# A change to a kernel

A Trainium2 kernel in Tile. Each change is traced through the code before it is run; then its result is given, and at the end why.

## The inputs

From the reference program:

~~~python
D_MODEL = 2048
BATCH = 1
SEQ = 256
DEPTH = 1
CHUNK = 64
MEM_LEN = 256
D_MIX = D_MODEL
D_POOL = D_MIX // 2
POOL_WINDOWS = (2, 4, 8, 16)
N_POOL_GROUPS = len(POOL_WINDOWS)
POOL_GROUP = D_POOL // N_POOL_GROUPS
D_GLA = D_MIX - D_POOL
GLA_HEADS = 4
GLA_DV = D_GLA // GLA_HEADS
GLA_DK = GLA_DV // 2
D_GLA_K = GLA_HEADS * GLA_DK
GLA_GATE_RANK = 16
GLA_GATE_TEMP = 16.0
XATTN_HEADS = 4
XATTN_HEAD_DIM = D_MODEL // XATTN_HEADS
D_FF = ((8 * D_MODEL // 3 + 255) // 256) * 256
RMS_EPS = 1e-6
IN_SPLITS = (D_POOL,
             D_POOL + D_GLA_K,
             D_POOL + 2 * D_GLA_K,
             D_POOL + 2 * D_GLA_K + D_GLA,
             D_POOL + 2 * D_GLA_K + 2 * D_GLA)
IN_COLS = D_POOL + 2 * D_GLA_K + 2 * D_GLA + GLA_GATE_RANK
kernel_name = "hymba_pool_gla_macaron_memxattn"
_drawn_inputs = setup_inputs
def setup_inputs(seed: int = 0) -> dict:
    key = jax.random.key(seed)
    ks = jax.random.split(key, 32)
    def dense(k, shape, fan_in):
        return jax.random.normal(k, shape, jnp.float32) * (fan_in ** -0.5)
    def gain(k, shape):
        return 1.0 + 0.02 * jax.random.normal(k, shape, jnp.float32)
    L = DEPTH
    return {
        "x": jax.random.normal(ks[0], (BATCH, SEQ, D_MODEL), jnp.float32),
        "mem": jax.random.normal(ks[1], (BATCH, MEM_LEN, D_MODEL), jnp.float32),
        "ffn1_norm": gain(ks[2], (L, D_MODEL)),
        "ffn1_w_gate": dense(ks[3], (L, D_MODEL, D_FF), D_MODEL),
        "ffn1_w_up": dense(ks[4], (L, D_MODEL, D_FF), D_MODEL),
        "ffn1_w_down": dense(ks[5], (L, D_FF, D_MODEL), D_FF),
        "mix_norm": gain(ks[6], (L, D_MODEL)),
        "w_in": dense(ks[7], (L, D_MODEL, IN_COLS), D_MODEL),
        "pool_w": dense(ks[8], (L, N_POOL_GROUPS, POOL_GROUP, POOL_GROUP), POOL_GROUP),
        "pool_scale": 1.0 + 0.1 * jax.random.normal(ks[9], (L, D_POOL), jnp.float32),
        "gla_w_a2": dense(ks[10], (L, GLA_GATE_RANK, D_GLA_K), GLA_GATE_RANK),
        "gla_b_a": 0.1 * jax.random.normal(ks[11], (L, D_GLA_K), jnp.float32),
        "gla_head_norm": gain(ks[12], (L, D_GLA)),
        "w_out": dense(ks[13], (L, D_MIX, D_MODEL), D_MIX),
        "xattn_norm": gain(ks[14], (L, D_MODEL)),
        "mem_norm": gain(ks[15], (L, D_MODEL)),
        "xattn_w_q": dense(ks[16], (L, D_MODEL, D_MODEL), D_MODEL),
        "xattn_w_kv": dense(ks[17], (L, D_MODEL, 2 * D_MODEL), D_MODEL),
        "xattn_w_o": dense(ks[18], (L, D_MODEL, D_MODEL), D_MODEL),
        "ffn2_norm": gain(ks[19], (L, D_MODEL)),
        "ffn2_w_gate": dense(ks[20], (L, D_MODEL, D_FF), D_MODEL),
        "ffn2_w_up": dense(ks[21], (L, D_MODEL, D_FF), D_MODEL),
        "ffn2_w_down": dense(ks[22], (L, D_FF, D_MODEL), D_FF),
        "final_norm": gain(ks[23], (D_MODEL,)),
    }
def setup_inputs(seed=0):
    import zlib
    import numpy as np
    out = dict(_drawn_inputs(seed))
    spreads = {}
    factors = {'ffn1_norm': 5.649,
     'mix_norm': 3.272,
     'gla_b_a': 3.692,
     'gla_head_norm': 8.0,
     'xattn_norm': 8.0,
     'mem_norm': 8.0,
     'ffn2_norm': 21.445,
     'final_norm': 8.263}
    for name, (base, spread) in spreads.items():
        noise = np.random.default_rng([zlib.crc32(name.encode()), seed]).standard_normal(out[name].shape)
        drawn = base * np.exp(spread * noise) if base else spread * noise
        out[name] = __import__('jax').numpy.asarray(drawn.astype(out[name].dtype))
    for name, factor in factors.items():
        out[name] = (out[name] * factor).astype(out[name].dtype)
    return out
~~~

## The kernel

This version passes the check below. Parts that the changes do not touch are left out, as marked.

~~~python
from contextlib import ExitStack
import concourse.bass as bass
import concourse.tile as tile
from concourse import mybir
from concourse.masks import make_identity
F32 = mybir.dt.float32
F32R = mybir.dt.float32r
AF = mybir.ActivationFunctionType
ALU = mybir.AluOpType
AX = mybir.AxisListType
PSUM = bass.MemoryType.PSUM
P = 128
D = 2048
S = 256
M = 256
FF = 5632
KT = D // P
NB = 512
CH = 64
H = 4
DK = 128
DV = 256
EPS = 1e-6
XHD = D // H
# ... lines 25 to 27 left out
class Stream:
# ... lines 29 to 31 left out
    def __init__(self):
        self.items = []
        self.units = []
        self.pending = []
        self.behind = set()
# ... lines 37 to 40 left out
    def op(self, f, after=0):
        self.pending.append((after, f))
        self._flush()
    def unit(self, load, f, split=None):
        self.items.append((len(self.units), f))
        self.units.append((load, split))
        self.pending = [(n - 1, h) for n, h in self.pending]
        self._flush()
    def clump_behind(self, at):
        return at + 1 < len(self.items) and getattr(self.items[at + 1][1], "clump", False)
    def emit(self, load, split):
        done, w, late = -1, {}, []
        for at, (u, f) in enumerate(self.items):
            if u is None:
# ... lines 55 to 60 left out
            while done < until:
                done += 1
                shared = done == until and self.clump_behind(at)
# ... lines 64 to 76 left out
def build(ctx, tc, I, out):
    nc = tc.nc
    st = Stream()
    head = ctx.enter_context(tc.tile_pool(name="head", bufs=1))
    main = ctx.enter_context(tc.tile_pool(name="main", bufs=1))
    wpool = ctx.enter_context(tc.tile_pool(name="wpool", bufs=1))
# ... lines 83 to 86 left out
    def open_scope(name, shared=None):
        def f():
            scope["shared"] = shared or {}
            scope["stack"] = ExitStack()
            scope["pool"] = scope["stack"].enter_context(
                tc.tile_pool(name=name, bufs=1, reuse_waits="tile")
            )
        return f
# ... lines 95 to 106 left out
        return psum.tile([P, 2, NB], F32, tag="ps", name=name)
# ... lines 108 to 118 left out
    def whole_lines(pool, shape, dt, tag, name, bufs=1):
# ... lines 120 to 138 left out
    Rcol = ctl("Rcol", [P, 2])
# ... lines 140 to 145 left out
    xs = main.tile([P, KT, 2, S], F32R, tag="xs", name="xs")
    ys = main.tile([P, KT, 2, S], F32R, tag="ys", name="ys")
# ... lines 148 to 154 left out
        ps = ptile(uid("pwarm"))
# ... lines 156 to 172 left out
    def diagonal(col):
        d = scope["pool"].tile([P, P], F32, tag="diag", name=uid("diag"), bufs=4)
        nc.vector.tensor_scalar_mul(d, ident, col)
# ... lines 176 to 178 left out
    def split_scaled(dst, kt, src, scale):
        hi = nc.scalar.activation(dst[:, kt, 0, :], src, AF.Copy, scale=scale)
        return hi, low_scaled(dst, kt, src, scale)
    def low_scaled(dst, kt, src, scale):
        return nc.vector.scalar_tensor_tensor(
            out=dst[:, kt, 1, :], in0=src, scalar=scale, in1=f32(dst[:, kt, 0, :]),
            op0=ALU.mult, op1=ALU.subtract,
        )
    def split_four(dst, kt, v, gain):
        for j in range(4):
            hi = nc.scalar.activation(
                dst[:, kt + j, 0, :], v[:, j, :], AF.Copy, scale=gcol(gain + kt + j)
# ... lines 191 to 204 left out
    def among_weights(f):
        scalar, vector = behind_weights(f)
        latest["vector"] = vector
        if scalar is not None:
            latest["scalar"] = scalar
# ... lines 210 to 224 left out
    def finish_norm(n, spread_too=True):
        nc.vector.tensor_reduce(out=sums, in_=ss[:, :, :n], axis=AX.X, op=ALU.add)
        done = rsqrt(Rcol, sums, D, 2)
        if spread_too:
            diag["R"] = [diagonal(Rcol[:, t : t + 1]) for t in range(2)]
        return done
    def spread_norm():
        ps = ptile(uid("ps"))
# ... lines 233 to 236 left out
    def joined(ps, dst, scale=None, first=False):
# ... lines 238 to 242 left out
        if scale is not None:
            nc.vector.tensor_tensor(out=dst, in0=dst, in1=bc(scale), op=ALU.mult)
    def block_a(srcs, act, evict, delays=(0, 1)):
        n_k = 4 * len(srcs)
        held = {}
        def unit(gi):
            def fn(wh, wl):
                if gi == 0:
                    held["ps"] = [ptile(uid("pa")) for _ in range(2)]
                wh, wl = (w.rearrange("p (k n) -> p k n", n=NB) for w in (wh, wl))
                for kk in range(4):
                    k = 4 * gi + kk
                    last = k == n_k - 1
                    a = act[:, k]
                    for n in range(4):
                        ps = held["ps"][n // 2][:, n % 2, :]
                        cols = slice(n * P, (n + 1) * P)
                        parts = [(ps, wh[:, kk, cols], a.rearrange("p a b -> p (a b)")),
                                 (ps[:, S:], wl[:, kk, cols], a[:, 0, :])]
                        if last:
                            parts.reverse()
                        for i, (o, w, x) in enumerate(parts):
                            nc.tensor.matmul(
                                o, w, x, start=k == 0 and i == 0, stop=last and i == 1
                            )
            return fn
        for gi, src in enumerate(srcs):
            st.unit(src, unit(gi))
        for p in range(2):
            st.op(lambda p=p: evict(p, held["ps"][p]), delays[p])
    def products(ps, act, k, h, wh, wl, first, last):
        tok = slice(h * P, (h + 1) * P)
        parts = [(act[:, k, 0, tok], wh), (act[:, k, 0, tok], wl), (act[:, k, 1, tok], wh)]
        for i, (a, w) in enumerate(parts):
            nc.tensor.matmul(ps, a, w, start=first and i == 0, stop=last and i == 2)
    def block_t(srcs, act, evict, delays=(0, 0), amid=None):
        n_k = 2 * len(srcs)
        held = {}
        def unit(gi):
            def fn(wh, wl):
                if gi == 0:
                    held["ps"] = [ptile(uid("pt")) for _ in range(2)]
                wh, wl = (w.rearrange("p (k j n) -> p k j n", j=2, n=NB) for w in (wh, wl))
                quarters = [(j, kk) for j in range(2) for kk in range(2)]
                if amid is not None and gi == 0:
                    quarters.sort(key=lambda q: q[1])
                for n, (j, kk) in enumerate(quarters):
                    if amid is not None and n == (1 if gi else 3):
                        amid(gi)
                    k = 2 * gi + kk
                    for h in range(2):
                        products(held["ps"][j][:, h, :], act, k, h, wh[:, kk, j], wl[:, kk, j],
                                 k == 0, k == n_k - 1)
            return fn
        for gi, src in enumerate(srcs):
            st.unit(src, unit(gi))
        for j in range(2):
            st.op(lambda j=j: evict(j, held["ps"][j]), delays[j])
# ... lines 301 to 313 stand in the diff
                t = t[:, : held * 2 * n * P].rearrange("p (g a n s) -> p g a n s", a=2, n=n, s=P)
                self.where.update({i + k: t[:, k] for k in range(held)})
            own = self.where[i]
            a, k = jtile(), slice(2 * g, 2 * g + 2)
            nc.vector.tensor_tensor(
                out=a.rearrange("p (k s) -> p k s", k=2), in0=f32(act[:, k, 0, :]),
                in1=f32(act[:, k, 1, :]), op=ALU.add,
            )
            a = a.rearrange("p (n s) -> p n s", n=4)
            p11, p21, p12, p22 = (a[:, m] for m in range(4))
            nc.vector.tensor_tensor(out=p11, in0=p11, in1=p21, op=ALU.subtract)
            nc.vector.tensor_tensor(out=p21, in0=p22, in1=p21, op=ALU.subtract)
            nc.vector.scalar_tensor_tensor(
                out=p22, in0=p11, scalar=-1.0, in1=p22, op0=ALU.mult, op1=ALU.subtract
            )
            added = nc.vector.tensor_tensor(out=p12, in0=p12, in1=p22, op=ALU.add)
            split(own[:, 0], own[:, 1], a[:, 4 - n :])
            if self.over:
                split(act[:, 2 * g, 0, P:], act[:, 2 * g, 1, P:], p11)
            return None, added
        def parts(self, g):
            i, n = self.pairs.index(g), 3 if self.over else 4
            t = [[self.where[i][:, p, m] for p in range(2)] for m in range(n)]
            return [[self.act[:, 2 * g, p, P:] for p in range(2)]] + t if self.over else t
    SHARE = 768
    def low_parts(lo, src, hi, shared):
        n = lo.shape[1] - (SHARE if shared else 0)
        in_turn("vector", lambda: nc.vector.tensor_tensor(
            out=lo[:, :n], in0=src[:, :n], in1=f32(hi[:, :n]), op=ALU.subtract
        ))
        if shared:
            rest = nc.gpsimd.tensor_tensor(
                out=lo[:, n:], in0=src[:, n:], in1=f32(hi[:, n:]), op=ALU.subtract
            )
# ... lines 348 to 355 left out
    def split_seven(u, raw, shared):
        t = shared_tile("T", 4 * NB, F32, f"T{u}", 1)
# ... lines 358 to 363 left out
        rh, rl = (shared_tile(n, 3 * NB, F32R, f"{n}{u}", 2) for n in ("xh", "xl"))
# ... lines 365 to 394 left out
    def block_s(srcs, act, sums, order, evict, merge=None, sevens=None, late=0, home=parts_tile,
                more=False):
        sevens = [g for g in order if g in (sevens or sums.pairs)]
        held, seen = {"banks": {}}, set()
# ... lines 399 to 439 left out
        def combine():
            e = held["e"] = home()
# ... lines 442 to 448 left out
            if merge is not None:
                merge(e[:, 2:4], e[:, 0:2])
            return None, last
        def join(j):
            if merge is not None:
                evict(j, held["ps"][j])
                return
            e = held["e"][:, 0:2] if j else held["e"][:, 2:4]
            among_weights(lambda: (None, nc.vector.tensor_tensor(
                out=e, in0=held["ps"][j], in1=e, op=ALU.add if j else ALU.subtract
            )))
            evict(j, e)
        for g in order:
            if g in sevens:
                st.unit(srcs[g], unit_s(g), split_seven)
                if g == sevens[-1]:
                    st.op(combine if merge else clump(lambda: among_weights(combine)), late)
            else:
                st.unit(srcs[g], unit_p(g))
# ... lines 468 to 470 left out
    def block_b(srcs, act, evict, delay=0):
        n_k = 4 * len(srcs)
        held = {}
        def unit(gi):
            def fn(wh, wl):
                if gi == 0:
                    held["ps"] = ptile(uid("pb"))
                wh, wl = (w.rearrange("p (k n) -> p k n", n=NB) for w in (wh, wl))
                for kk in range(4):
                    k = 4 * gi + kk
                    for h in range(2):
                        products(held["ps"][:, h, :], act, k, h, wh[:, kk], wl[:, kk],
                                 k == 0, k == n_k - 1)
            return fn
        for gi, src in enumerate(srcs):
            st.unit(src, unit(gi))
        st.op(lambda: evict(held["ps"]), delay)
# ... lines 488 to 491 left out
    def wblock(w, n0, k0=0, nk=KT):
        def src(k):
            return lambda raw: wload(raw.rearrange("p (k n) -> p k n", n=NB), w, k, 4, n0)
        return [src(k0 + k) for k in range(0, nk, 4)]
    loaded = []
    def wwide(w, n0, k0=0, nk=KT):
        def src(k):
            def load(raw):
                raw = raw.rearrange("p (k n) -> p k n", n=2 * NB)
                if len(loaded) < 3:
                    for kk in range(2):
                        parts = (0, NB) if not loaded else (0,)
                        for c in parts:
                            n = 2 * NB // len(parts)
                            wload(raw[:, kk : kk + 1, c : c + n], w, k + kk, 1, n0 + c, n)
                else:
                    wload(raw, w, k, 2, n0, 2 * NB)
                next(first_loads, None)
                loaded.append(1)
            return load
        return [src(k0 + k) for k in range(0, nk, 2)]
# ... lines 513 to 520 left out
    def gain_columns(names, queue):
# ... lines 522 to 524 left out
        for name, at, n in names:
            queue.dma_start(t[at : at + n, :], I[name].rearrange("o (k p) -> (o k) p", p=P))
    def turn_gains(lo, hi):
        ps = ptile(uid("pgain"))
# ... lines 529 to 537 left out
    def load_x(c):
# ... lines 539 to 541 left out
        at = (c % 4) * S
        nc.sync.dma_start(
            xrows[b][:, :, at : at + S],
# ... lines 545 to 554 left out
    def x_chunk(c):
# ... lines 556 to 562 left out
        for j in range(2):
            rows["parts", c, j] = split_scaled(xs, k + j, v[:, j, :], gcol(G_FFN1 + k + j))
# ... lines 565 to 579 left out
    def fetch_x(b, src=None):
        t = x_tile(b)
        for h in range(2):
            rows_h = slice(h * P, (h + 1) * P)
            nc.sync.dma_start(
                t[:, h], X[b][rows_h, :] if src is None else src[rows_h, b * 2 * NB : (b + 1) * 2 * NB]
# ... lines 586 to 589 left out
    def residual(scale, b, last=1):
        def evict(j, ps):
            x = x_cols((2 * b + j) * NB, NB)
            nc.vector.scalar_tensor_tensor(
                out=x, in0=ps, scalar=scale, in1=x, op0=ALU.mult, op1=ALU.add
            )
            if j == last:
                store_x(b)
        return evict
    def early_parts(scale, b):
        def merge(minus, plus):
            for j, e, s in ((1, plus, scale), (0, minus, -scale)):
# ... lines 602 to 614 left out
    def fold(c, gain):
# ... lines 616 to 622 left out
        def parts():
            return split_four(xs, 4 * c, v, gain)
        among_weights(parts) if c >= 2 else parts()
# ... lines 626 to 628 left out
    class IntoX:
        def __init__(self, pairs, after, orders, sevens, over=True, room=2, folds=(1, 1, 1, 1)):
            self.sums, self.folds = Sums("ye", ys, pairs, over, room), folds
            self.after, self.orders, self.sevens = after, orders, sevens
        def make_sums(self, after=None):
            for g, n in zip(self.sums.pairs, after or self.after):
                st.op(lambda g=g: among_weights(lambda: self.sums.make(g)), n)
    WHOLE = IntoX((0, 4), (2, 5), ((1, 2, 3, 5, 0, 6, 4, 7), (1, 2, 0, 3, 4, 5, 6, 7)),
                  ((0, 4), (0, 4)))
    OUTPUT = IntoX((0, 4, 6), (0, 4, 9), ((1, 2, 3, 5, 0, 6, 4, 7), (1, 2, 0, 3, 4, 5, 6, 7)),
                   ((0, 4), (0, 4, 6)), room=3, folds=(1, 1, 2, 2))
    REST = IntoX((0,), (2,), ((1, 2, 3, 4, 0, 5), None), ((0,), ()), False)
    END = IntoX((0,), None, None, None)
    def into_x(w, act, scale, gain=None, k0=0, nk=KT, spread_too=True, src=None, way=OUTPUT):
        for b in range(2):
            st.op(lambda b=b: fetch_x(b, src), 2)
            cols = wwide(w, b * 2 * NB, k0, nk)
            if way.sevens[b]:
                block_s(cols, act, way.sums, way.orders[b], residual(scale, b, 0),
                        early_parts(scale, b), way.sevens[b])
            else:
                block_t(cols, act, residual(scale, b))
            if gain is not None:
                for j in range(2):
                    st.op(lambda c=2 * b + j: fold(c, gain), way.folds[2 * b + j])
        if gain is not None:
# ... lines 655 to 660 left out
    def ffn(wg, wu, wd, down, amid=None, end=None):
        gate = {}
        x_sums = Sums("xe", xs, PAIRS, True, 4)
# ... lines 664 to 666 left out
        def ev_gate(j, c, fresh):
# ... lines 668 to 671 left out
            for h in range(2):
                nc.scalar.activation(g[:, h, :], c[:, h, :], AF.Silu, scale=Rcol[:, h : h + 1])
        def late_up(held, j, c):
            behind_weights(lambda: ev_up(j, c, held))
        def ev_up(j, c, held=gate):
            g = held[j]
            for h in range(2):
                nc.vector.scalar_tensor_tensor(
                    out=g[:, h, :], in0=c[:, h, :], scalar=Rcol[:, h : h + 1], in1=g[:, h, :],
                    op0=ALU.mult, op1=ALU.mult,
                )
        def turn(g, k, queued=False):
            v = rows_turned(g)
            parts = lambda: split(ys[:, k : k + 4, 0, :], ys[:, k : k + 4, 1, :], v)
            among_weights(parts) if queued else parts()
        for i, g in enumerate(PAIRS):
            st.op(lambda g=g: among_weights(lambda: x_sums.make(g)), (2, 4, 6, 8)[i])
        for lo, n in FF_PARTS:
            whole = n == KT // 4
            for b in range(0, n - 1, 2):
                n0 = (lo + b) * NB
                if lo == b == 0:
                    block_t(wwide(wg, n0), xs, lambda j, ps: ev_gate(j, ps, 1), amid=amid)
                else:
                    block_s(wwide(wg, n0), xs, x_sums, ORDER, lambda j, c: ev_gate(j, c, 0))
# ... lines 697 to 700 left out
                block_s(wwide(wu, n0), xs, x_sums, ORDER, up.__setitem__, late=1)
# ... lines 702 to 704 left out
                          0 if into_down else 3)
                wait = 1 if into_down else CLEAR
                for j in range(2):
                    st.op(lambda j=j, b=b, held=held, queued=not into_down: turn(
                        held[j], 4 * (b + j), queued), wait)
            if lo + n == FF // NB and end is not None:
                end.make_sums((7,))
            if n % 2:
                def both(j, c):
                    if j:
                        ev_gate(1, c, 0)
                        gate[0] = gate[1]
                    else:
                        ev_up(0, c)
                block_s(wtwo(wu, wg, (lo + n - 1) * NB), xs, x_sums, ORDER, both)
                st.op(lambda n=n: turn(gate[0], 4 * (n - 1)), 1)
            down(wd, 4 * lo, 4 * n, lo + n == FF // NB, WHOLE if whole else end or REST)
    st.op(lambda: spare_transposes(12))
    st.op(lambda: turn_gains(0, G_MIX))
    st.op(lambda: x_chunk(0))
    st.op(lambda: spare_transposes(4))
    for c in range(8):
        st.op(lambda c=c: x_squares(c), min(c + 1, 6))
    def first_factor():
        nc.scalar.activation(chain[:, 1, 0:2], invc[:, 0:2], AF.Sqrt)
        done = finish_norm(8, False)
        return nc.scalar.activation(sums, Rcol, AF.Silu), done
    st.op(lambda: among_weights(first_factor), 6)
    st.op(more_gains, 14)
    st.op(lambda: turn_gains(G_MIX, G_END), 35)
    def down_first(wd, k0, nk, last, way):
        way.make_sums()
        into_x(wd, ys, 0.5, G_MIX if last else None, k0, nk, src=None if k0 else I["x"][0],
               way=way)
# ... lines 739 to 745 stand in the diff
        t = whole_lines(scope["pool"], shape, F32, tag or name, uid(name), bufs)
        mix[name] = t
        return t
    def mixer_constants():
        keep = mt("keep", [P, S])
        nc.gpsimd.memset(keep, 1.0)
        for c in range(S // CH):
            nc.gpsimd.memset(keep[:, c * CH : c * CH + 1], 0.0)
        wa2 = mt("wa2", [32, H * DK])
        for i in range(2):
            nc.sync.dma_start(wa2[16 * i : 16 * i + 16, :], I["gla_w_a2"][0])
    st.op(mixer_constants, 2)
    def m4():
        return scope["pool"].tile([P, 2 * 2 * (S + PAD)], F32, tag="m4", name=uid("m4"), bufs=3)
    def as_pad(t):
        return t[:, : 2 * (S + PAD)].rearrange("p (a b) -> p a b", a=2)
    def as_four(t):
        return t[:, : 4 * S].rearrange("p (a b) -> p a b", a=4)
    def ev_pool(b):
        def evict(p, ps):
            g = 2 * b + p
            w = WINDOWS[g]
            u, s0, s1 = (as_pad(m4()) for _ in range(3))
            L = S + PAD
            nc.gpsimd.memset(u[:, :, :PAD], 0.0)
            joined(ps, u[:, :, PAD:], rows["R"])
            src, dst, other, n = u, s0, s1, 1
            while n < w:
                lo = 2 * n - 1
                nc.vector.tensor_tensor(
                    out=dst[:, :, lo:L], in0=src[:, :, lo:L], in1=src[:, :, lo - n : L - n], op=ALU.add
                )
                src, dst, other, n = dst, other, dst, 2 * n
            nc.vector.scalar_tensor_tensor(
                out=src[:, :, PAD : PAD + w - 1], in0=src[:, :, PAD : PAD + w - 1], scalar=float(w),
                in1=bc(invc[:, : w - 1]), op0=ALU.mult, op1=ALU.mult,
            )
            nc.vector.scalar_tensor_tensor(
                out=src[:, :, PAD:], in0=src[:, :, PAD:], scalar=1.0 / w, in1=u[:, :, PAD:],
                op0=ALU.mult, op1=ALU.subtract,
            )
            split_pair(ys, 8 + 2 * g, src[:, :, PAD:])
        return evict
    def load_pool(raw):
# ... lines 790 to 793 left out
    def pool_unit(wh, wl):
        wh, wl = (w.rearrange("p (g t d) -> p g t d", g=4, t=2) for w in (wh, wl))
        for g in range(4):
# ... lines 797 to 799 left out
            for dt in range(2):
                parts = [(w, ct, a) for ct in range(2) for w, a in ((wh, 0), (wl, 0), (wh, 1))]
                for n, (w, ct, a) in enumerate(parts):
                    nc.tensor.matmul(
                        ps[:, dt, :], w[:, g, ct, dt * P : (dt + 1) * P],
                        ys[:, 8 + 2 * g + ct, a, :], start=n == 0, stop=n == 5,
                    )
            mix["pp", g] = ps
    def pool_out(g):
        for dt in range(2):
            split_scaled(ys, 2 * g + dt, mix["pp", g][:, dt, :], gcol(G_PS + 2 * g + dt))
    def load_a(raw):
        nc.sync.dma_start(
            raw[:, : KT * 16].rearrange("p (k c) -> p k c", c=16),
            w_in[:, 8 * NB :].rearrange("(k p) c -> p k c", p=P),
# ... lines 815 to 820 left out
    def a_unit(w):
        ps = mix["pa"] = ptile(uid("pa"))
        w = w.rearrange("p (k c) -> p k c", c=P)
        for k in range(KT):
            nc.tensor.matmul(
                ps[:, 0, :], w[:, k, :], xs[:, k].rearrange("p a b -> p (a b)"),
                start=k == 0, stop=k == KT - 1,
            )
    def ev_a():
        ps = mix["pa"]
        c = ctile()
        t = mt("aT", [32, S])
# ... lines 833 to 835 left out
    def decay():
        v = four(ptile(uid("pz")))
        for h in range(H):
            nc.tensor.matmul(
                v[:, h, :], mix["wa2"][:, h * DK : (h + 1) * DK], mix["aT"], start=True, stop=True
            )
        z, e, cum = (as_four(m4()) for _ in range(3))
        for h in range(H):
            nc.scalar.activation(z[:, h, :], v[:, h, :], AF.Identity, bias=gcol(G_BA + h))
        nc.scalar.activation(e, z, AF.Abs)
        nc.scalar.activation(e, e, AF.Exp, scale=-1.0)
# ... lines 847 to 850 left out
        for h in range(H):
            nc.vector.tensor_tensor_scan(
                out=cum[:, h, :], data0=mix["keep"], data1=z[:, h, :], initial=0.0,
                op0=ALU.mult, op1=ALU.add,
            )
        ends = cum.rearrange("p h (c t) -> p (h c) t", t=CH)[:, :, CH - 1 : CH]
        E = mt("E", [P, 4 * 4])
        nc.scalar.activation(E, ends.rearrange("p a b -> p (a b)"), AF.Exp, scale=1.0 / 16)
        nc.vector.tensor_tensor(
            out=e.rearrange("p h (c t) -> p (h c) t", t=CH),
            in0=ends.to_broadcast([P, 16, CH]),
            in1=cum.rearrange("p h (c t) -> p (h c) t", t=CH), op=ALU.subtract,
        )
        nc.scalar.activation(e, e, AF.Exp, scale=1.0 / 16)
        nc.gpsimd.tensor_tensor(out=e, in0=e, in1=bc(rows["R"], H), op=ALU.mult)
        mix["e"] = e
        Ev = E.rearrange("p (h c) -> p h c", c=4)
        F = mt("F", [P, 3, 4])
        nc.vector.tensor_tensor(out=F[:, 0, :], in0=Ev[:, :, 1], in1=Ev[:, :, 2], op=ALU.mult)
        nc.vector.tensor_tensor(out=F[:, 1, :], in0=Ev[:, :, 2], in1=Ev[:, :, 3], op=ALU.mult)
        nc.vector.tensor_tensor(out=F[:, 2, :], in0=F[:, 0, :], in1=Ev[:, :, 3], op=ALU.mult)
    def ev_q(p, ps):
        if p == 0:
            mt("q", [P, H, S])
        q = mix["q"][:, 2 * p : 2 * p + 2, :]
        joined(ps, q)
        nc.vector.scalar_tensor_tensor(
            out=q, in0=q, scalar=DK ** -0.5, in1=bc(rows["R"]), op0=ALU.mult, op1=ALU.mult
        )
    def ev_k(p, ps):
        if p == 0:
            mt("k", [P, H, S])
        k = mix["k"][:, 2 * p : 2 * p + 2, :]
        joined(ps, k)
        nc.vector.tensor_tensor(out=k, in0=k, in1=mix["e"][:, 2 * p : 2 * p + 2, :], op=ALU.mult)
    block_a(wblock(w_in, 0), xs, ev_pool(0))
    block_a(wblock(w_in, NB), xs, ev_pool(1))
    st.unit(load_a, a_unit, split_a)
# ... lines 889 to 910 stand in the diff
        f = lambda i: F[:, i, h : h + 1]
        QD = m4()
        at = (0, 3 * CH, 5 * CH)
        factors = {(0, 1): e(1), (0, 2): f(0), (0, 3): f(2), (1, 2): e(2), (1, 3): f(1), (2, 3): e(3)}
        for j in range(3):
            nc.scalar.copy(QD[:, at[j] + j * CH : at[j] + (j + 1) * CH], q[:, j * CH : (j + 1) * CH])
            for c in range(j + 1, 4):
                nc.vector.tensor_scalar_mul(
                    QD[:, at[j] + c * CH : at[j] + (c + 1) * CH], q[:, c * CH : (c + 1) * CH],
                    factors[j, c],
                )
        ps = ptile(uid("pq"))
        for j in range(4):
            part = slice((j % 2) * CH, (j % 2 + 1) * CH)
            rhs = QD[:, at[j] + j * CH : at[j] + S] if j < 3 else q[:, 3 * CH :]
            nc.tensor.matmul(
                ps[part, j // 2, j * CH : S], kd[:, j * CH : (j + 1) * CH], rhs, start=True, stop=True
            )
        s = mix["ST"]
        for j in range(4):
# ... lines 931 to 945 stand in the diff
        q = mix["osq", h] = ttile()
        nc.scalar.activation(q, po[:, :, :S], AF.Square)
        i = h % 2
        nc.vector.tensor_copy(mix["oz", h // 2][:, 2 * i : 2 * i + 2, :], po[:, :, :S])
    def head_squares(h):
        sq = mix["osq", h]
        nc.vector.tensor_tensor(out=sq[:, 0, :], in0=sq[:, 0, :], in1=sq[:, 1, :], op=ALU.add)
    def head_norms(b):
        pn = ptile(uid("pn"))
        for i in range(2):
            sq = mix["osq", 2 * b + i]
            for t in range(2):
                nc.tensor.matmul(
                    pn[:, 0, 2 * i + t : 2 * i + t + 1], sq[:, 0, t * P : (t + 1) * P],
                    ones[:, 0:1], start=True, stop=True,
                )
        r = mt("r", [P, 4])
        rsqrt(r, pn[:, 0, :4], DV, 4)
        mix["diag"] = [diagonal(r[:, i : i + 1]) for i in range(4)]
    def head_scale(b):
        ps = ptile(uid("ps"))
        for i in range(4):
            spread(ps[:, i // 2, :], i % 2, mix["diag"][i])
        for i in range(2):
            oz = mix["oz", b][:, 2 * i : 2 * i + 2, :]
            nc.vector.tensor_tensor(out=oz, in0=oz, in1=bc(ps[:, i, :S]), op=ALU.mult)
    def ev_g(b):
        def evict(p, ps):
            h = 2 * b + p
            t = ttile()
            joined(ps, t, rows["R"], b == 0)
            nc.scalar.activation(t, t, AF.Silu)
            for vt in range(2):
                nc.vector.scalar_tensor_tensor(
                    out=t[:, vt, :], in0=mix["oz", b][:, 2 * p + vt, :], scalar=gcol(G_HN + 2 * h + vt),
                    in1=t[:, vt, :], op0=ALU.mult, op1=ALU.mult,
# ... lines 982 to 997 stand in the diff
    OUT_HOMES = {"T": [("kv", D, 2)], "xh": [("kv", D, 2), ("att", 3 * NB, 2)],
                 "xl": [("att", 3 * NB, 2), ("PT", D, 1)]}
    Q_HOMES = {"T": [("sg", D, 2)], "xh": [("att", 3 * NB, 2)],
               "xl": [("PT", D, 1), ("att", 3 * NB, 2)]}
    KV_TURNS = [("att", 3 * NB, 2)] * 2 + [("att", 3 * NB, 2), ("kv", D, 2), ("att", 3 * NB, 2)] * 3
    KV_HOMES = {"T": [("sg", D, 2)], "xh": KV_TURNS, "xl": KV_TURNS}
    def homes(of):
        return lambda: scope.update(shared={tag: list(of[tag]) for tag in of})
    st.op(open_scope("s_x"), 1)
    st.op(homes(OUT_HOMES), 1)
    xa = {}
    def xt(name, shape, dt=F32, tag=None, bufs=1):
        t = whole_lines(scope["pool"], shape, dt, tag or name, uid(name), bufs)
        xa[name] = t
        return t
    def mem_in():
        for h in range(2):
            t = xt(f"mem{h}", [P, D], tag="kv", bufs=2)
            nc.sync.dma_start(t, I["mem"][0, h * P : (h + 1) * P, :])
    def mem_squares(lo, hi):
        for c in range(lo, hi):
            row_squares([xa[f"mem{h}"][:, c * S : (c + 1) * S] for h in range(2)], c)
    def mem_norm():
        nc.vector.tensor_reduce(out=sums, in_=ss, axis=AX.X, op=ALU.add)
        rsqrt(Rm, sums, D, 2)
        for h in range(2):
            nc.vector.tensor_scalar_mul(xa[f"mem{h}"], xa[f"mem{h}"], Rm[:, h : h + 1])
    def mem_fold(c):
        v = four(ptile(uid("tm")))
        for j in range(4):
            for h in range(2):
                nc.tensor.transpose(
                    v[:, j, h * P : (h + 1) * P],
                    xa[f"mem{h}"][:, c * NB + j * P : c * NB + (j + 1) * P], ident,
                )
        split_four(xs, 4 * c, v, G_MEM)
    OUTPUT.make_sums((1, 4, 9))
    into_x(I["w_out"][0], ys, 1.0, G_X, spread_too=False)
# ... lines 1036 to 1038 left out
        st.op(lambda c=c: behind_weights(lambda: mem_squares(2 * c, 2 * c + 2)), c + 3)
    st.op(lambda: behind_weights(mem_norm), 7)
    w_q, w_kv, w_o = I["xattn_w_q"][0], I["xattn_w_kv"][0], I["xattn_w_o"][0]
    q_sums, Q_ORDER = Sums("ye", xs, (4, 5), True, 2), ((0, 1, 2, 3, 6, 4, 5, 7),
                                                        (0, 1, 4, 2, 5, 3, 6, 7))
    Q_SEVENS = ((4,), (4, 5))
    kv_sums = Sums("ye", xs, (0, 4, 2), True, 3)
    KEY_ORDER, KV_ORDER = (1, 5, 2, 0, 3, 6, 4, 7), (1, 5, 3, 0, 6, 4, 2, 7)
    held = {}
    def ev_Q(b):
        def evict(j, c):
            for h in range(2):
                nc.scalar.activation(c[:, h, :], c[:, h, :], AF.Copy, scale=xa["Rq"][:, h : h + 1])
            held["Q", b, j] = c
        return evict
    def turn_Q(b, j):
        k = 8 * b + 4 * j
        split(ys[:, k : k + 4, 0, :], ys[:, k : k + 4, 1, :], rows_turned(held["Q", b, j]))
# ... lines 1057 to 1060 left out
    def ev_V(b):
        def evict(j, c):
            V = xa["V", 2 * b + j] = xt("V", [P, 2, 2, XHD], F32R, tag="kv", bufs=2)
            split(V[:, :, 0, :], V[:, :, 1, :], c)
        return evict
    def logits(h):
        ps = ptile(uid("pl"))
        for t in range(2):
            tok = slice(t * P, (t + 1) * P)
            parts = [(d, a, b) for d in range(4) for a, b in ((0, 0), (0, 1), (1, 0))]
            for i, (d, a, b) in enumerate(parts):
                nc.tensor.matmul(
                    ps[:, t, :M], ys[:, 4 * h + d, a, tok], xa["K", h][:, d, b, :],
# ... lines 1074 to 1086 left out
    def probs(h):
        ps = ptile(uid("pt"))
# ... lines 1089 to 1091 left out
                    ps[:, mtile, t * P : (t + 1) * P], xa["P", h][:, t, mtile * P : (mtile + 1) * P], ident
                )
        if h % 2 == 0:
            xt("PT", [P, D], F32R)
# ... lines 1096 to 1099 left out
    def values(h):
        for p in range(2):
            ps = ptile(uid("pv"))
            for d in range(2):
                col = slice((2 * p + d) * P, (2 * p + d + 1) * P)
                parts = [(m, a, b) for m in range(2) for a, b in ((0, 0), (0, 1), (1, 0))]
                for i, (m, a, b) in enumerate(parts):
                    nc.tensor.matmul(
                        ps[:, d, :S], xa["V", h][:, m, a, col], xa["PT", h][:, m, b, :],
                        start=i == 0, stop=i == 5,
                    )
            split_pair(ys, 4 * h + 2 * p, ps[:, :, :S])
    def query_factor():
        xt("Rq", [P, 2])
        nc.vector.tensor_scalar_mul(xa["Rq"], Rcol, XHD ** -0.5)
    st.op(query_factor, 3)
    for g, after in zip(q_sums.pairs, (3, 7)):
        st.op(lambda g=g: among_weights(lambda: q_sums.make(g)), after)
    for b in range(2):
        block_s(wwide(w_q, b * 2 * NB), xs, q_sums, Q_ORDER[b], ev_Q(b), sevens=Q_SEVENS[b])
        for j in (1, 0):
            st.op(lambda b=b, j=j: turn_Q(b, j), 1)
        if b == 0:
            for c, after in enumerate((5, 7, 6, 9)):
                st.op(lambda c=c: mem_fold(c), after)
    st.op(homes(KV_HOMES))
    for g, after in zip(kv_sums.pairs, (0, 2, 5)):
        st.op(lambda g=g: among_weights(lambda: kv_sums.make(g)), after)
    for b in range(2):
        block_s(wwide(w_kv, b * 2 * NB), xs, kv_sums, KV_ORDER if b else KEY_ORDER,
# ... lines 1130 to 1137 left out
        block_s(wwide(w_kv, D + b * 2 * NB), xs, kv_sums, KV_ORDER, ev_V(b))
# ... lines 1139 to 1142 left out
    into_x(w_o, ys, 1.0, G_FFN2, spread_too=False)
    st.op(close_scope, 1)
    st.op(open_scope("s_ffn2"), 1)
    fin = {}
    def last_gain():
        t = scope["pool"].tile([P, 4 * 6 * P], F32, tag="xe", name="gB")
        fin["gB"] = t[:, :D]
        nc.sync.dma_start(fin["gB"], I["final_norm"].partition_broadcast(P))
    def down_last(wd, k0, nk, last, way):
        if last:
            down_end(wd, k0, nk, way)
        else:
            way.make_sums()
            into_x(wd, ys, 0.5, None, k0, nk, way=way)
    def end_parts(b):
        def home():
            n = (4 * 6 * P, 4 * NB)[b]
            t = scope["pool"].tile([P, n], F32, tag=("xe", "T")[b], name=uid("eb"))
            return t[:, : 4 * NB].rearrange("p (a n) -> p a n", a=4)
        return home
    END_ORDER = ((1, 2, 3, 0, 4), (1, 2, 0, 3, 4))
    def down_end(wd, k0, nk, way):
        acc_ps, kept = {}, []
        def mm(b, k, h, wh, wl):
            wh, wl = (w.rearrange("p (k j n) -> p k j n", j=2, n=NB) for w in (wh, wl))
            for j in range(2):
# ... lines 1169 to 1171 left out
                for kk in range(2):
                    products(acc_ps[nb][:, h, :], ys, k + kk, h, wh[:, kk, j], wl[:, kk, j],
# ... lines 1174 to 1183 left out
        def update(nb, h):
            if h == 0:
                t = scope["pool"].tile([P, 3 * NB], F32, tag=("xh", "xl")[nb % 2], name=uid("O"), bufs=2)
# ... lines 1187 to 1202 left out
        def row_factor(h, between=None):
            t, r = sums[:, h : h + 1], Rcol[:, h : h + 1]
            v, q = chain[:, 0, h : h + 1], chain[:, 1, h : h + 1]
            in_order(nc.vector.tensor_reduce(out=t, in_=ss[:, h, :4], axis=AX.X, op=ALU.add))
            in_order(nc.vector.tensor_scalar(
                out=v, in0=t, scalar1=0.25 / D, scalar2=0.25 * EPS, op0=ALU.mult, op1=ALU.add
# ... lines 1209 to 1217 left out
        def finish(engine, h, c, lo=0, hi=NB, queue=nc.sync):
            at = slice(c * NB + lo, c * NB + hi)
            x, r = fin[c][:, h, lo:hi], Rcol[:, h : h + 1]
            o = x_cols(c * NB, NB)[:, h, lo:hi]
            if engine is nc.scalar:
                in_order(nc.scalar.activation(o, x, AF.Copy, scale=r))
            elif h == 1 and c >= 2:
                in_order(nc.vector.scalar_tensor_tensor(
                    out=o, in0=o, scalar=r, in1=fin["gB"][:, at], op0=ALU.mult, op1=ALU.mult
# ... lines 1227 to 1229 left out
            if queue is not None:
                store(h, c * NB + lo, hi - lo, queue)
        def store(h, at, n, queue):
            return queue.dma_start(
                out[0, h * P : (h + 1) * P, at : at + n], x_cols(at, n)[:, h]
# ... lines 1235 to 1261 left out
        def ready_sqrt():
            tc.keep_in_program_order(nc.scalar.activation(sums, Rcol, AF.Sqrt))
# ... lines 1264 to 1267 left out
        for b in range(2):
            into = lambda j, ps: acc_ps.__setitem__(2 + j, ps)
            block_s(wwide(wd, b * 2 * NB, k0, nk - 2), ys, way.sums, END_ORDER[b],
                    into if b else residual(0.5, 0, None), early_parts(0.5, b), (0,),
                    home=end_parts(b), more=b == 1)
        for b in range(2):
            st.unit(wwide(wd, b * 2 * NB, k0 + nk - 2, 2)[0], end_unit(b))
# ... lines 1275 to 1279 left out
        raws[u] = wpool.tile([P, 4 * NB], F32, tag="raw", name=f"raw{u}", bufs=st.RAW)
        st.units[u][0](raws[u])
    def split_unit(u, own, shared):
        raw = raws.pop(u)
        if own is split_seven:
            return split_seven(u, raw, shared)
        parts = [
            wpool.tile([P, 4 * NB], F32R, tag=t, name=f"{t}{u}", bufs=st.AHEAD + 1)
            for t in (("wh",) if own else ("wh", "wl"))
        ]
        if own:
            own(parts[0], raw)
# ... lines 1292 to 1304 left out
    open_scope("s_ffn1")()
# ... lines 1306 to 1310 left out
_INS = ['x', 'mem', 'ffn1_norm', 'ffn1_w_gate', 'ffn1_w_up', 'ffn1_w_down', 'mix_norm', 'w_in',
# ... lines 1312 to 1314 left out
_OUT = (1, S, D)
# ... lines 1316 to 1333 left out
~~~

## The check

Each version is built for the chip and then run in the instruction-level simulator with its race detector on. The run must end, and the outputs must be finite and agree with the reference within bounds. A version can fail by a data race, a semaphore race, a deadlock, NaN or inf, wrong values, a read of memory that it has not written, or a refusal by the build. The simulator fills memory that was never written with NaN and refuses most reads of bytes that still belong to an earlier tile. Tile gives a tile its slot at its first write; tiles of one tag take their slots in the order in which the code first writes them, while other ready work may be reordered; a deadlock over slots is found when the kernel is built. The race detector takes semaphore waits and drains, with what follows from them, as order. Queue order serves between TensorE's matmuls and transposes, except in the row-tile case below; on another engine it does not order a compute instruction's write after an earlier compute instruction's read, whatever the distance. It also counts as data races, when nothing orders them, two engines on one PSUM bank and 32-partition quadrant, reads included; two matmuls from different row tiles of one tiling mode into one bank and quadrant; and two Pool instructions in which different Q7 cores both read or both write the same 16 partitions, the cores being counted from each operand's start partition. A wait on an engine's compute instruction covers its earlier compute instructions. Most reads of SBUF or PSUM bytes last written under another tensor's name are refused, padding included.

## Change 1, to the kernel above

~~~diff
--- before.py
+++ after.py
@@ -301,13 +301,13 @@
     def jtile():
         return tmp.tile([P, NB], F32, tag="j", name=uid("j"))
     class Sums:
-        def __init__(self, name, act, pairs, over, room):
+        def __init__(self, name, act, pairs, over, room, where=None):
             self.name, self.act, self.pairs, self.over = name, act, pairs, over
-            self.room, self.where = room, {}
+            self.room, self.where = room, where or {}
         def make(self, g):
             act, i = self.act, self.pairs.index(g)
             n = 3 if self.over else 4
-            if i == 0 or i >= self.room:
+            if i not in self.where:
                 room, tag = (self.room, self.name) if i == 0 else (1, f"{self.name}{i}")
                 t = scope["pool"].tile([P, room * 6 * P], F32R, tag=tag, name=uid(tag))
                 held = min(len(self.pairs), self.room) if i == 0 else 1
@@ -739,7 +739,8 @@
     ffn(I["ffn1_w_gate"][0], I["ffn1_w_up"][0], I["ffn1_w_down"][0], down_first,
         amid_first)
     st.op(close_scope, 1)
-    st.op(open_scope("s_mix"), 1)
+    MIX_HOMES = {"T": [("T", D, 1)], "xh": [("xh", 3 * NB, 1)], "xl": [("xl", 3 * NB, 1)]}
+    st.op(open_scope("s_mix", MIX_HOMES), 1)
     w_in = I["w_in"][0]
     mix = {}
     def mt(name, shape, tag=None, bufs=1):
@@ -889,22 +890,25 @@
     st.op(ev_a)
     st.op(decay, 2)
     block_a(wblock(w_in, 2 * NB), xs, ev_q)
+    def in_ys(i):
+        t = ys[:, 2 * i : 2 * i + 2].rearrange("p k a s -> p (k a s)")
+        return t.rearrange("p (a n s) -> p a n s", a=2, n=4)
+    v_sums = Sums("ve", xs, (2, 4, 6), False, 3, {i: in_ys(i) for i in range(3)})
+    for g, after in zip(v_sums.pairs, (0, 1, 2)):
+        st.op(lambda g=g: among_weights(lambda: v_sums.make(g)), after)
     block_a(wblock(w_in, 3 * NB), xs, ev_k)
-    st.unit(load_pool, pool_unit)
-    for g in range(4):
-        st.op(lambda g=g: pool_out(g))
-    def ev_v(b):
-        def evict(ps):
-            if b == 0:
-                mt("v", [P, 2, 2 * NB])
-                s = mt("ST", [P, 2, S])
-                nc.gpsimd.memset(s[64:128, 0, 0:CH], 0.0)
-                nc.gpsimd.memset(s[64:128, 1, 2 * CH : 3 * CH], 0.0)
-            for h in range(2):
-                nc.scalar.activation(
-                    mix["v"][:, h, b * NB : (b + 1) * NB], ps[:, h, :], AF.Copy, scale=Rcol[:, h : h + 1]
-                )
-        return evict
+    def v_home():
+        return mt("v", [P, 4, NB])
+    def ev_v(j, c):
+        for h in range(2):
+            nc.scalar.activation(c[:, h, :], c[:, h, :], AF.Copy, scale=Rcol[:, h : h + 1])
+    def v_part(t, col):
+        j, at = divmod(col, NB)
+        return mix["v"][:, 2 * (1 - j) + t, at : at + P]
+    def score_tile():
+        s = mt("ST", [P, 2, S], "wa2")
+        nc.gpsimd.memset(s[64:128, 0, 0:CH], 0.0)
+        nc.gpsimd.memset(s[64:128, 1, 2 * CH : 3 * CH], 0.0)
     def scores(h):
         q, kd, E, F = mix["q"][:, h, :], mix["k"][:, h, :], mix["E"], mix["F"]
         e = lambda c: E[:, 4 * h + c : 4 * h + c + 1]
@@ -931,15 +935,15 @@
             part = slice((j % 2) * CH, (j % 2 + 1) * CH)
             nc.vector.tensor_copy(s[part, j // 2, j * CH :], ps[part, j // 2, j * CH : S])
     def attend(h):
-        s, v = mix["ST"], mix["v"]
+        s = mix["ST"]
         po = ptile(uid("po"))
         for vt in range(2):
             col = h * DV + vt * P
             nc.tensor.matmul(
-                po[:, vt, :S], v[:, 0, col : col + P], s[:, 0, :], start=True, stop=False
+                po[:, vt, :S], v_part(0, col), s[:, 0, :], start=True, stop=False
             )
             nc.tensor.matmul(
-                po[:, vt, 2 * CH : S], v[:, 1, col : col + P], s[:, 1, 2 * CH :], start=False, stop=True
+                po[:, vt, 2 * CH : S], v_part(1, col), s[:, 1, 2 * CH :], start=False, stop=True
             )
         if h % 2 == 0:
             mix["oz", h // 2] = as_four(m4())
@@ -982,16 +986,18 @@
                 )
             split_pair(ys, 8 + 2 * h, t)
         return evict
-    for b in range(2):
-        block_b(wblock(w_in, (4 + b) * NB), xs, ev_v(b))
-        for i in range(2):
-            h = 2 * b + i
-            at = 1 + i - b
-            st.op(lambda h=h: scores(h), at)
-            st.op(lambda h=h: attend(h), at + 1)
-            st.op(lambda h=h: head_squares(h), at + 1)
-        st.op(lambda b=b: head_norms(b), 5 - 2 * b)
-        st.op(lambda b=b: head_scale(b), 6 - b)
+    block_s(wwide(w_in, 4 * NB), xs, v_sums, tuple(range(8)), ev_v, home=v_home)
+    st.unit(load_pool, pool_unit)
+    for g in range(4):
+        st.op(lambda g=g: pool_out(g))
+    st.op(score_tile)
+    for h in range(H):
+        st.op(lambda h=h: scores(h), h)
+        st.op(lambda h=h: attend(h), h + 1)
+        st.op(lambda h=h: head_squares(h), h + 1)
+        if h % 2:
+            st.op(lambda b=h // 2: head_norms(b), h + 2)
+            st.op(lambda b=h // 2: head_scale(b), h + 3)
     block_a(wblock(w_in, 6 * NB), xs, ev_g(0), (0, 0))
     block_a(wblock(w_in, 7 * NB), xs, ev_g(1))
     st.op(close_scope, 1)
~~~

### Trace

1. Hunks in order.
 - `Sums.__init__` takes `where`; `make` replaces the test `i == 0 or i >= self.room` by `i not in self.where`. This touches every `Sums`: "xe", the "ye" ones in `IntoX`, `q_sums`, `kv_sums` and the new "ve".
 - `MIX_HOMES` gives the scope s_mix the shared tags T, xh and xl.
 - A new `v_sums` over `xs`, pairs (2, 4, 6), lives in `ys` columns 0 to 5. `load_pool`/`pool_unit`/`pool_out` leave this place. `v_home`, `ev_v`, `v_part` and `score_tile` are new, and `ST` takes tag "wa2".
 - `attend` reads `v_part(t, col)`.
 - The two `block_b` calls become one `block_s(wwide(w_in, 4 * NB), ...)`, followed by the pool unit and the scores/attend ops with new delays.

2. The views in `in_ys`. `ys[:, 2i:2i+2]` is [P, 2, 2, 256], which flattens to 1024 elements; `a=2, n=4` leaves s=128. With `over=False`, n = 4, so `split(own[:, 0], own[:, 1], a[:, 0:4])` moves [P, 4, 128] into [P, 4, 128]. The dtype is F32R, as in the old tile. For pairs 2, 4, 6 the slices `slice(2 * g, 2 * g + 2)` are 4:6, 8:10 and 12:14, all inside KT = 16.

3. Do the sums in `ys` meet other data? `ev_pool` calls `split_pair(ys, 8 + 2 * g, ...)`, columns 8 to 15. `pool_out` writes `2 * g + dt`, columns 0 to 7, and its `st.op` now stands after `block_s`. The sums are tile accesses of `ys`, so Tile orders `pool_out`'s writes behind the matmuls that read columns 0 to 5. No printed line lets `pool_out` come earlier in the code.

4. The layout of v. `join(j)` takes `held["e"][:, 0:2] if j else held["e"][:, 2:4]`, so j = 0 is at index 2 and j = 1 at index 0. `v_part`: col 0 gives j = 0, index 2 + t; col 512 gives j = 1, index 0 + t; col 896 (h = 3, vt = 1) gives j = 1, at = 384, ending at 512. The two mappings agree. `ev_v` scales `c[:, h, :]` in place with the token factor `Rcol[:, h : h + 1]`, the factor the old `ev_v` used.

5. `ST` under "wa2". `wa2` is [32, 512] and `ST` is [P, 2, 256], both 2048 bytes per partition at the printed shapes. `wa2` is last read by `decay`'s matmuls, which are queued well before `score_tile`. The Pool memsets clear partitions 64 to 127 of columns 0:64 in half 0 and 128:192 in half 1, as before; Tile puts them after the release of `wa2`. This closes.

6. The changed test in `make`, for the `Sums` objects made once. For `x_sums` (room 4, built inside each `ffn` call), the first trip finds `where` empty, takes a tile, and `self.where.update({i + k: ...})` fills `held` entries. The next i below room is found in `where`, and an i at or above room is absent and gets its own tile. For a single pass the old and new tests agree. `where or {}` also gives a fresh dict each time.

7. Are any objects made once and used repeatedly? `WHOLE = IntoX((0, 4), ...)`, `OUTPUT` and `REST` are built once in `build`, and each constructs one `Sums("ye", ys, ...)`. `make_sums` runs `self.sums.make(g)` at each use. Under the old test i == 0 always took a new tile in the current `scope["pool"]`. Under the new test `where` already holds 0 after the first use, and the printed class has no line that clears it. The second and later uses therefore write the first tile again.

8. `WHOLE` by hand. `FF // NB` is 11, and `whole = n == KT // 4` means parts of 4. The table `FF_PARTS` is left out, but `WHOLE` exists for those parts and `down(..., WHOLE if whole else end or REST)` passes it in both `ffn` calls: `down_first` calls `way.make_sums()` and so does `down_last` when not last. First trip in s_ffn1: i = 0 absent, tile "ye" of 2 * 768 elements, entries 0 and 1 set. Any later trip in s_ffn1: entries present, same tile rewritten, which Tile can order by its write-after-read tracking. First trip in s_ffn2: `where[0]` is still the tile of the pool s_ffn1, and that pool's scope has been closed by `st.op(close_scope, 1)`.

9. What that does to slots. A tile's release depends on all its accessors, and the accessors of the s_ffn1 "ye" tile now include sums made in ffn2. `REST` (also named "ye", with a tile from the same pool at `bufs=1`) needs that slot in s_ffn1. Its sums feed ffn1's last down projection, whose result reaches ffn2 through `x`. So REST's first write waits for a release that waits for ffn2, which waits for REST. That is a cycle if ffn1 has a short last part, which 11 blocks in parts of 4 force.

10. `OUTPUT`, independently of `FF_PARTS`. `OUTPUT.make_sums((1, 4, 9))` takes "ye" in s_x for w_out. Then `q_sums = Sums("ye", xs, (4, 5), True, 2)` and `kv_sums = Sums("ye", xs, (0, 4, 2), True, 3)` each take tag "ye" with no `bufs`, in a pool of `bufs=1`. Later `into_x(w_o, ys, 1.0, G_FFN2, ...)` runs with the default `way=OUTPUT`, and `block_s` reads `OUTPUT.sums` parts for sevens (0, 4) and (0, 4, 6). The lines that would call `make_sums` for w_o are left out, but either way the parts come from `where[0]`, the first tile. Its release waits for w_o's matmuls, w_o needs `values`, which needs `logits` from the Q sums, and `q_sums` waits for that release. This is a second cycle, between s_x's own tiles.

11. Could the failure take another form? A simulator refusal would need the scheduler to have reused the slot. The release rule used in step 9 gives a slot wait that never ends, found when the kernel is built, before any simulated read.

12. Remaining places. `block_s` with `home=v_home` calls `mt("v", [P, 4, NB])` once, and `combine` writes it before `join`. `shared_tile`'s body is left out, so T, xh and xl in s_mix cannot be followed line by line, and the total space cannot be formed. `order=tuple(range(8))` includes the sevens 2, 4 and 6, with `g == sevens[-1]` at 6, so `combine` is queued.

13. Weighing: the new v path closes in every printed step. The altered test in `make` breaks the reused `WHOLE` and `OUTPUT` sums on every schedule, because tiles of one tag with one slot now wait for work that depends on them. The forecast is a slot deadlock found at build time; a refusal of a stale tile is the nearest alternative.

Verdict before the run: it deadlocks (chance of passing: 4 in 100).

### Result

The version deadlocked.

~~~text
DeadlockException: Deadlock detected!
Tile ye133_4711 (needed by I-4718, InstTensorCopy from kernel.py::216) is waiting for a slot of tag 'ye' of pool 's_ffn1' (bufs=1); all of that tag's slots are held by ye61_1536.
Tile wh127_4828 (needed by I-4830, InstTensorCopy from kernel.py::1308) is waiting for a slot of tag 'wh' of pool 'wpool' (bufs=3); all of that tag's slots are held by wh124_4724, wh125_4762, wh126_4792.
Tile raw130_4832 (needed by I-4833, InstDMACopy from kernel.py::489) is waiting for a slot of tag 'raw' of pool 'wpool' (bufs=3); all of that tag's slots are held by raw127_4736, raw128_4766, raw129_4796.
If the tiles on a line above must be live at the same time, raise bufs= for their tag or give some of them another tag.
  line 1337, in kernel: nc = program({name: arrays[f"in_{name}"].shape for name in _INS})
  line 1330, in program: with tile.TileContext(nc, schedule_with_timeline_sim=True) as tc, ExitStack() as ctx:
~~~

## Trying a fix

Step 9 found it: `ye133_4711` waits for the one slot of tag 'ye' in 's_ffn1', held by `ye61_1536`, likely the tile that `WHOLE` keeps. `make` must again take a tile at `i == 0` at every use, except for sums given their place.

~~~diff
--- before.py
+++ after.py
@@ -304,9 +304,9 @@
         def __init__(self, name, act, pairs, over, room, where=None):
             self.name, self.act, self.pairs, self.over = name, act, pairs, over
-            self.room, self.where = room, where or {}
+            self.room, self.where, self.placed = room, where or {}, where is not None
         def make(self, g):
             act, i = self.act, self.pairs.index(g)
             n = 3 if self.over else 4
-            if i not in self.where:
+            if not self.placed and (i == 0 or i >= self.room):
                 room, tag = (self.room, self.name) if i == 0 else (1, f"{self.name}{i}")
                 t = scope["pool"].tile([P, room * 6 * P], F32R, tag=tag, name=uid(tag))
~~~

Every `Sums` without a given `where` allocates as in the passing kernel, so `WHOLE` and `OUTPUT` stop carrying tiles into later uses, while `v_sums` still uses `ys`. The risk is what the deadlock hid: xh and xl have one buffer each in s_mix. The printed part of the v path closes, so passing is likelier than not. Chance of passing: 77 in 100.

The patched version passed the check.

The pass confirms that restoring the old test for sums without a given place removes the deadlock; the patched version was not run on a chip. It cures the fault for the check: `v_sums` still uses `ys`, and nothing of the change is given up. Naming `WHOLE` as the holder rests on the left-out `FF_PARTS`. The test on `self.placed` covers the other `Sums` too, and no printed place is left to mend.

## Why change 1 failed

The deciding rule comes from Tile's release step: with `bufs=1`, a second tile of a tag waits for the first one's last accessor. Before the change, `i == 0 or i >= self.room` took a fresh tile from the current `scope["pool"]` at every `make_sums`, so the uncleared `where` of a `Sums` built once was overwritten and carried no tile into later work.

On a chip. The build stops while the instructions are being ordered, so no program exists and nothing reaches a chip.

The trace in hindsight. Steps 7 to 9 decided it: the uncleared `where`, the s_ffn1 tile reused in the second feed-forward block, and `REST` waiting for its slot.

Steps 8 and 9 rested on the left-out `FF_PARTS` and on the second call of `ffn`, which is left out too; the message's second "ye" tile in s_ffn1 supports them. The second cycle, in step 10, was not shown by any run: the message names s_ffn1 and wpool, not s_x. The patched version does not have it, since `OUTPUT` takes a fresh tile at each `make` with i = 0. Step 12 left the shared tags and the space total open, and took the order of `combine` partly from left-out lines; the patched version keeps that path unchanged and passed.

To carry over. When an allocation guard becomes a test of whether an entry exists, list every object that outlives one use or one pool scope. Check that its cached tile is not used again after another tile of the same tag and slot has to be written.
